# A change to a kernel

A Trainium2 kernel in Tile for eight cores. Each change is traced through the code before it is run; then its result is given, and at the end why.

## The reference

~~~python
import math
import jax, jax.numpy as jnp
from jax import lax
import numpy as np
D_MODEL = 1024
BATCH = 1
SEQ = 2048
DEPTH = 1
MIX_WIDTH = D_MODEL
CONV_WIDTH = MIX_WIDTH // 2
SSM_WIDTH = MIX_WIDTH - CONV_WIDTH
CONV_KERNEL = 31
SSM_GROUP = 16
SSM_GROUPS = SSM_WIDTH // SSM_GROUP
SSM_STATE = 64
IN_COLS = 2 * CONV_WIDTH + SSM_WIDTH
FFN_HIDDEN = ((8 * D_MODEL + 3 * 256 - 1) // (3 * 256)) * 256
DT_MIN = 1e-3
DT_MAX = 1e-1
NORM_EPS = 1e-6
kernel_name = "hybrid_conformer_s5_parallel_encoder"
def rms_norm(x, g):
    xf = x.astype(jnp.float32)
    y = xf * lax.rsqrt(jnp.mean(xf * xf, axis=-1, keepdims=True) + NORM_EPS)
    return (y * g.astype(jnp.float32)).astype(x.dtype)
def layer_norm(x, g, b):
    xf = x.astype(jnp.float32)
    mu = jnp.mean(xf, axis=-1, keepdims=True)
    var = jnp.mean(jnp.square(xf - mu), axis=-1, keepdims=True)
    y = (xf - mu) * lax.rsqrt(var + NORM_EPS)
    return (y * g.astype(jnp.float32) + b.astype(jnp.float32)).astype(x.dtype)
def depthwise_conv(h, w, b):
    c = h.shape[-1]
    y = lax.conv_general_dilated(
        h, w[:, None, :].astype(h.dtype), window_strides=(1,),
        padding=[(CONV_KERNEL // 2, CONV_KERNEL // 2)],
        dimension_numbers=("NWC", "WIO", "NWC"), feature_group_count=c)
    return y + b.astype(h.dtype)
def _linear_combine(e1, e2):
    a1, b1 = e1
    a2, b2 = e2
    return a2 * a1, a2 * b1 + b2
def s5_direction(u_c, a_re, a_im, log_dt, b_re, b_im, c_re, c_im, reverse):
    f32 = jnp.float32
    lam = lax.complex(a_re.astype(f32), a_im.astype(f32))
    dt = jnp.exp(log_dt.astype(f32))[:, None]
    a_bar = jnp.exp(lam * dt)
    b_bar = ((a_bar - 1.0) / lam)[:, :, None] * lax.complex(b_re.astype(f32), b_im.astype(f32))
    bu = jnp.einsum("blgh,gph->blgp", u_c, b_bar)
    a_seq = jnp.broadcast_to(a_bar, (1, u_c.shape[1]) + a_bar.shape)
    _, states = lax.associative_scan(_linear_combine, (a_seq, bu), reverse=reverse, axis=1)
    c_mat = lax.complex(c_re.astype(f32), c_im.astype(f32))
    return jnp.real(jnp.einsum("blgp,ghp->blgh", states, c_mat))
def s5_mixer(u, a_re, a_im, log_dt, b_re, b_im, c_re, c_im, d_skip, glu_w, glu_b):
    bsz, length, _ = u.shape
    uf = u.astype(jnp.float32).reshape(bsz, length, SSM_GROUPS, SSM_GROUP)
    u_c = uf.astype(jnp.complex64)
    y_fwd = s5_direction(u_c, a_re[0], a_im[0], log_dt[0], b_re[0], b_im[0], c_re[0], c_im[0], False)
    y_bwd = s5_direction(u_c, a_re[1], a_im[1], log_dt[1], b_re[1], b_im[1], c_re[1], c_im[1], True)
    y = (y_fwd + y_bwd).reshape(bsz, length, SSM_WIDTH) + d_skip.astype(jnp.float32) * uf.reshape(bsz, length, SSM_WIDTH)
    z = jax.nn.gelu(y)
    z = z * jax.nn.sigmoid(z @ glu_w.astype(jnp.float32) + glu_b.astype(jnp.float32))
    return z.astype(u.dtype)
def setup_float32(seed: int = 0) -> dict:
    key = jax.random.key(0)
    ks = jax.random.split(key, 24)
    f32 = jnp.float32
    L2 = (DEPTH, 2)
    def nrm(k, shape, scale):
        return jax.random.normal(k, shape, f32) * scale
    def gain(k, shape):
        return 1.0 + 0.05 * jax.random.normal(k, shape, f32)
    n_idx = jnp.arange(SSM_STATE, dtype=f32)
    a_im_base = jnp.broadcast_to(math.pi * n_idx, L2 + (SSM_GROUPS, SSM_STATE))
    return {
        "x": jax.random.normal(ks[0], (BATCH, SEQ, D_MODEL), f32),
        "mix_norm_pre": gain(ks[1], (DEPTH, D_MODEL)),
        "mix_norm_post": gain(ks[2], (DEPTH, D_MODEL)),
        "w_in": nrm(ks[3], (DEPTH, D_MODEL, IN_COLS), D_MODEL ** -0.5),
        "conv_dw_w": nrm(ks[4], (DEPTH, CONV_KERNEL, CONV_WIDTH), CONV_KERNEL ** -0.5),
        "conv_dw_b": nrm(ks[5], (DEPTH, CONV_WIDTH), 0.02),
        "conv_ln_g": gain(ks[6], (DEPTH, CONV_WIDTH)),
        "conv_ln_b": nrm(ks[7], (DEPTH, CONV_WIDTH), 0.02),
        "ssm_a_re": -0.5 + 0.01 * jax.random.normal(ks[8], L2 + (SSM_GROUPS, SSM_STATE), f32),
        "ssm_a_im": a_im_base + 0.01 * jax.random.normal(ks[9], L2 + (SSM_GROUPS, SSM_STATE), f32),
        "ssm_log_dt": jax.random.uniform(ks[10], L2 + (SSM_GROUPS,), f32, math.log(DT_MIN), math.log(DT_MAX)),
        "ssm_b_re": nrm(ks[11], L2 + (SSM_GROUPS, SSM_STATE, SSM_GROUP), (2 * SSM_GROUP) ** -0.5),
        "ssm_b_im": nrm(ks[12], L2 + (SSM_GROUPS, SSM_STATE, SSM_GROUP), (2 * SSM_GROUP) ** -0.5),
        "ssm_c_re": nrm(ks[13], L2 + (SSM_GROUPS, SSM_GROUP, SSM_STATE), (2 * SSM_STATE) ** -0.5),
        "ssm_c_im": nrm(ks[14], L2 + (SSM_GROUPS, SSM_GROUP, SSM_STATE), (2 * SSM_STATE) ** -0.5),
        "ssm_d": nrm(ks[15], (DEPTH, SSM_WIDTH), 1.0),
        "ssm_glu_w": nrm(ks[16], (DEPTH, SSM_WIDTH, SSM_WIDTH), SSM_WIDTH ** -0.5),
        "ssm_glu_b": nrm(ks[17], (DEPTH, SSM_WIDTH), 0.02),
        "w_out": nrm(ks[18], (DEPTH, MIX_WIDTH, D_MODEL), MIX_WIDTH ** -0.5),
        "ffn_norm_pre": gain(ks[19], (DEPTH, D_MODEL)),
        "ffn_norm_post": gain(ks[20], (DEPTH, D_MODEL)),
        "ffn_w_gate": nrm(ks[21], (DEPTH, D_MODEL, FFN_HIDDEN), D_MODEL ** -0.5),
        "ffn_w_up": nrm(ks[22], (DEPTH, D_MODEL, FFN_HIDDEN), D_MODEL ** -0.5),
        "ffn_w_down": nrm(ks[23], (DEPTH, FFN_HIDDEN, D_MODEL), FFN_HIDDEN ** -0.5),
    }
def reference_float32(x, mix_norm_pre, mix_norm_post, w_in, conv_dw_w, conv_dw_b, conv_ln_g, conv_ln_b,
              ssm_a_re, ssm_a_im, ssm_log_dt, ssm_b_re, ssm_b_im, ssm_c_re, ssm_c_im, ssm_d,
              ssm_glu_w, ssm_glu_b, w_out, ffn_norm_pre, ffn_norm_post, ffn_w_gate, ffn_w_up,
              ffn_w_down):
    for layer in range(DEPTH):
        h = rms_norm(x, mix_norm_pre[layer])
        proj = h @ w_in[layer]
        conv_val = proj[..., :CONV_WIDTH]
        conv_gate = proj[..., CONV_WIDTH:2 * CONV_WIDTH]
        u = proj[..., 2 * CONV_WIDTH:]
        c = conv_val * jax.nn.sigmoid(conv_gate)
        c = depthwise_conv(c, conv_dw_w[layer], conv_dw_b[layer])
        c = jax.nn.silu(layer_norm(c, conv_ln_g[layer], conv_ln_b[layer]))
        s = s5_mixer(u, ssm_a_re[layer], ssm_a_im[layer], ssm_log_dt[layer], ssm_b_re[layer],
                     ssm_b_im[layer], ssm_c_re[layer], ssm_c_im[layer], ssm_d[layer],
                     ssm_glu_w[layer], ssm_glu_b[layer])
        mixed = jnp.concatenate([c, s.astype(c.dtype)], axis=-1) @ w_out[layer]
        x = x + rms_norm(mixed, mix_norm_post[layer])
        h = rms_norm(x, ffn_norm_pre[layer])
        f = (jax.nn.silu(h @ ffn_w_gate[layer]) * (h @ ffn_w_up[layer])) @ ffn_w_down[layer]
        x = x + rms_norm(f, ffn_norm_post[layer])
    return x
_drawn_inputs = setup_float32
def setup_float32(seed=0):
    import zlib
    import numpy as np
    out = dict(_drawn_inputs(seed))
    spreads = {}
    factors = {'conv_ln_b': 4.017,
     'ssm_a_re': 200.0,
     'ssm_glu_b': 8.0,
     'ssm_a_im': 34.608,
     'ssm_log_dt': 37.296,
     'ssm_b_re': 48.248,
     'ssm_b_im': 48.28,
     'ssm_c_re': 47.488,
     'ssm_c_im': 48.432}
    for name, (base, spread) in spreads.items():
        noise = np.random.default_rng([zlib.crc32(name.encode()), seed]).standard_normal(out[name].shape)
        drawn = base * np.exp(spread * noise) if base else spread * noise
        out[name] = __import__('jax').numpy.asarray(drawn.astype(out[name].dtype))
    for name, factor in factors.items():
        out[name] = (out[name] * factor).astype(out[name].dtype)
    return out
def setup_inputs():
    return {k: jnp.asarray(v).astype(jnp.bfloat16) for k, v in setup_float32(0).items()}
def reference(**inputs):
    out = reference_float32(**{k: v.astype(jnp.float32) for k, v in inputs.items()})
    return jax.tree.map(lambda v: v.astype(jnp.bfloat16), out)
~~~

## The kernel

This version passes the check below. Parts that the changes do not touch are left out, as marked.

~~~python
import contextlib
import numpy as np
import ml_dtypes
import concourse.bass as bass
import concourse.tile as tile
from concourse import mybir
from concourse.libnrt import PhysicalAddress, get_dma_mask_from_physical, logical_to_physical_core_id
F32 = mybir.dt.float32
BF16 = mybir.dt.bfloat16
ALU = mybir.AluOpType
ACTF = mybir.ActivationFunctionType
NB = 2
T = 8 * NB
NC = 2048 // T
NK = T + 1 + NC
EPS = 1e-6
TWO_PI = 2.0 * np.pi
SIN_SCALE = 6.283185
MAGIC = 1.5 * 2.0 ** 23
def input_shard_spec():
    return {}
def kernel(tc, ins, outs):
    nc = tc.nc
    out = outs[0]
    PE, DVE, ACT, POOL = nc.tensor, nc.vector, nc.scalar, nc.gpsimd
# ... lines 26 to 31 left out
    kk_np = np.tile(np.concatenate([np.arange(T + 1), T * np.arange(NC)]).astype(np.float32)[None], (128, 1))
    consts_np = np.concatenate([ident_np, mask8_np, shift_np, kk_np], axis=1).astype(ml_dtypes.bfloat16)
    NCON = consts_np.shape[1]
    consts_d = nc.inline_tensor(consts_np, name="consts_d")
    sync_dep = mybir.DependencyInfo(mybir.DependencyClass.Sync, mybir.DependencyReason.SCHED_ONLY)
    def after(load, inst):
        tc.add_manual_dep(load.ins, inst.ins.name, sync_dep, reason="keeps the DMA engines free for a send")
    with tc.sbuf_pool(name="sb", bufs=1) as sb, \
# ... lines 40 to 44 left out
        def bank(dt=F32, cols=512):
            return psp.tile([128, cols], dt, name="ps", tag="ps")
        def slow(eng, out_, in_):
            return eng.dma_start(out=out_, in_=in_, allow_slow_non_contiguous=True)
        def chan_vec(name, n, behind=None):
            t_ = sb.tile([128, n], BF16, name="v_" + name)
            ld = slow(nc.sync, t_[:], ins[name][0].rearrange("(k p) -> p k", p=128))
            if behind is not None:
                after(ld, behind)
            return t_
        def chan_load(name, pat, behind):
            t_ = sb.tile([128, 4], BF16, name="v_" + name)
            after(slow(nc.sync, t_[:], ins[name][0].rearrange(pat, c=4)), behind)
            return t_
        QO, QN = 16, 48
        QW = QN + 15
        T0 = ea.tile([8, QW, 8], BF16, name="T0")
# ... lines 62 to 66 left out
        consts = sb.tile([128, NCON], BF16, name="consts")
# ... lines 68 to 73 left out
        X = sb.tile([128, 2, 1024], BF16, name="X")
# ... lines 75 to 79 left out
        def win_load(sec, parts=2):
            win[sec] = ea.tile([128, 8, 512], BF16, name=f"win{sec}")
            for h in range(parts):
                win_half(sec, h)
        def win_half(sec, h):
            ks = slice(4 * h, 4 * h + 4)
            return nc.sync.dma_start(out=win[sec][:, ks], in_=winv[:, ks, sec:sec + 512])
        win_u = [ea.tile([128, 4, 512], BF16, name=f"win_u{i}") for i in range(2)]
        def win_u_load(i):
            nc.sync.dma_start(out=win_u[i][:], in_=winv[:, 4 * i:4 * i + 4, 1024:1536])
        a_raw = sb.tile([128, 2, 4], BF16, name="a_raw")
        ldt = sb.tile([128, 4], BF16, name="ldt")
        Bt = ea.tile([128, 2, 4, 16], BF16, name="Bt")
        Crow = ea.tile([128, 2, 64], BF16, name="Crow")
# ... lines 94 to 104 left out
        half_pi = sb.tile([128, 1], F32, name="half_pi")
        POOL.memset(half_pi[:], float(np.pi / 2))
        mhalf = sb.tile([128, 2], F32, name="mhalf")
        POOL.memset(mhalf[:], -0.5)
        mask8f = sb.tile([128, 8], F32, name="mask8f")
        POOL.tensor_copy(out=mask8f[:], in_=mask8)
        ones = sb.tile([128, 128], BF16, name="ones")
# ... lines 112 to 123 left out
        dc0 = sb.tile([16, 4], BF16, name="dc0")
# ... lines 125 to 128 left out
        Tq = ea.tile([128, QN, 8], BF16, name="Tq")
        cbias = sb.tile([128, 4], BF16, name="cbias")
# ... lines 131 to 137 left out
        junk = sb.tile([128, 1024], BF16, name="junk")
        def rstd_of(ss, parts, eps, name):
            r = wk.tile([128, 1], F32, name="rs_" + name)
            m = wk.tile([128, 1], F32, name="rm_" + name)
            if parts == 2:
                DVE.scalar_tensor_tensor(out=m[:], in0=ss[:, 0:1], scalar=eps, in1=ss[:, 1:2],
                                         op0=ALU.add, op1=ALU.add)
            else:
                DVE.tensor_scalar(out=m[:], in0=ss[:, 0:1], scalar1=eps, scalar2=None, op0=ALU.add)
            POOL.tensor_tensor(out=r[:], in0=m[:], in1=mhalf[:, 0:1], op=ALU.pow)
            return r
        def square_sum(src, ss, i, j=0):
            ACT.activation(out=junk[:, j:j + src.shape[-1]], in_=src, func=ACTF.Square, scale=1.0 / 32,
                           accum_out=ss[:, i:i + 1])
        def diagonal(r):
            d = wk.tile([128, 128], BF16, name="dgx")
            DVE.tensor_scalar(out=d[:], in0=ident, scalar1=r[:, 0:1], scalar2=None, op0=ALU.mult)
            return d
        def transposed(xs, d):
            pt = (bank(), bank())
            for k in range(8):
                PE.matmul(pt[k // 4][:, k % 4 * 128:(k % 4 + 1) * 128], lhsT=xs[:, k * 128:(k + 1) * 128], rhs=d[:],
                          start=True, stop=True)
            return pt
        def evacuate_v(pt, dst, t, g):
            DVE.tensor_tensor(out=dst[:, 0:4, t * 128:(t + 1) * 128],
                              in0=pt[0][:, 0:512].rearrange("p (k n) -> p k n", k=4),
                              in1=g[:, 0:4].unsqueeze(2).to_broadcast([128, 4, 128]), op=ALU.mult)
        def evacuate_a(pt, dst, t, gf):
            for k in range(4, 8):
                ACT.activation(out=dst[:, k, t * 128:(t + 1) * 128], in_=pt[1][:, (k - 4) * 128:(k - 3) * 128],
                               func=ACTF.Copy, scale=gf[:, k:k + 1])
        def evacuate(pt, dst, t, g, gf):
            evacuate_v(pt, dst, t, g)
            evacuate_a(pt, dst, t, gf)
        def warm(n):
            wb = bank()
            for _ in range(n):
                PE.matmul(wb[:], lhsT=ident, rhs=consts[:, 0:512], start=True, stop=True)
        warm(7)
        gpre_f = sb.tile([128, 8], F32, name="gpre_f")
        hT = ea.tile([128, 8, 256], BF16, name="hT")
        sqs = [sb.tile([128, 2], F32, name=f"sqx{t}") for t in range(2)]
        npar = [0]
        def par(n=4, nm=None):
            npar[0] += 1
            return sb.tile([128, n], F32, name=nm or f"par{npar[0]}")
        def tt(o, a, b, op, eng=DVE):
            eng.tensor_tensor(out=o, in0=a, in1=b, op=op)
        def ts(o, a, s1, s2, o0, o1=None, eng=DVE):
            if o1 is None:
                eng.tensor_scalar(out=o, in0=a, scalar1=s1, scalar2=None, op0=o0)
            else:
                eng.tensor_scalar(out=o, in0=a, scalar1=s1, scalar2=s2, op0=o0, op1=o1)
        are, aim = a_raw[:, 0, :], a_raw[:, 1, :]
        xr, th, trn, rnd, fr, afr, sh, ch, lm, tmp, den = (par() for _ in range(11))
        mag = ea.tile([128, 4, T + 1], F32, name="mag")
        ang = ea.tile([128, 4, NK], F32, name="ang")
        angr = ea.tile([128, 4, NK], F32, name="angr")
        absa = ea.tile([128, 4, NK], F32, name="absa")
        Sn = ea.tile([128, 4, T + 1], F32, name="Sn")
        Cs = ea.tile([128, 4, T + 1], F32, name="Cs")
        Cb = ea.tile([128, 4, NC], BF16, name="Cb")
        S2 = ea.tile([128, 4, 2, NC], BF16, name="S2")
# ... lines 202 to 205 left out
        dt_ = sb.tile([128, 4], F32, name="dt_")
        rst = []
        junk_v = sb.tile([128, 512], BF16, name="junk_v")
# ... lines 209 to 221 left out
        ACT.preload_act_table_set("silu_and_others")
        ts(trn[:], trn[:], float(1.0 / TWO_PI), None, ALU.mult)
        dgs.append(diagonal(rst[1]))
        ts(rnd[:], trn[:], MAGIC, -MAGIC, ALU.add, ALU.add)
# ... lines 226 to 240 left out
        uT = ea.tile([128, 4, 256], BF16, name="uT")
        cT = ea.tile([128, 4, 256], BF16, name="cT")
        U = ea.tile([128, 4, 256], BF16, name="U")
        Cc = ea.tile([128, 4, 256], BF16, name="Cc")
        ZS = ea.tile([128, 4, 256], BF16, name="ZS")
        CS = ea.tile([128, 4, 256], BF16, name="CS")
        Zr = ea.tile([128, 4, 256], BF16, name="Zr")
        Cr = ea.tile([128, 4, 256], BF16, name="Cr")
        A2A = "R (S h) c n -> S (R h) c n"
        def win_cols(k, sec, ct):
            if sec == 1024:
                return win_u[k // 4][:, k % 4, ct * 128:(ct + 1) * 128]
            return win[sec][:, k, :].rearrange("p (a q c) -> p a c q", a=4, c=2)[:, ct // 2, ct % 2]
        with tc.collective(replica_groups=groups, shared_outs=[U[:], Cc[:], Zr[:], Cr[:]], sems=6) as cc:
            s_u, s_c, s_c3, s_d, s_z, s_k = cc.sems
            def exchange_halves(dst, src, sem, cts=slice(0, 4)):
                inc = 0
                for b in range(2):
                    r_ = slice(b * 64, b * 64 + 64)
                    inc += cc.remote_dma_broadcast_einops(dst[r_, cts], src[r_, cts], remote_sem=sem, rearrange=A2A, sizes={"h": 8})
                cc.wait_inc(sem, inc, acquire=[dst[:, cts]])
                return cc.last_trigger
            def exchange(dst, src, sem, cts=slice(0, 4)):
                inc = cc.remote_dma_broadcast_einops(dst[:, cts], src[:, cts], remote_sem=sem, rearrange=A2A, sizes={"h": 16})
                cc.wait_inc(sem, inc, acquire=[dst[:, cts]])
                return cc.last_trigger
            XS = ea.tile([128, 4, 2, NC + 2], BF16, name="XS")
            POOL.memset(XS[:, :, :, 0:1], 0.0)
            POOL.memset(XS[:, :, :, NC + 1:NC + 2], 0.0)
            CM = ea.tile([128, 8, 3, 16, 8], BF16, name="CM")
            def conv_matrix(e):
                w_ = Tq[:, :, e].rearrange("p (d t) -> p d t", t=16)[:, :, ::-1]
                POOL.tensor_tensor(out=CM[:, e], in0=w_.unsqueeze(3).to_broadcast([128, 3, 16, 8]),
                                   in1=mask8.unsqueeze(1).unsqueeze(1).to_broadcast([128, 3, 16, 8]), op=ALU.mult)
# ... lines 275 to 282 left out
            Pr = ea.tile([128, 4, T + 1], F32, name="Pr")
            Pi = ea.tile([128, 4, T + 1], F32, name="Pi")
            E1, q1, q2, w1, w2 = par(), par(), par(), par(8), par(8)
            cq2 = sb.tile([128, 2, 4], F32, name="cq2")
# ... lines 287 to 306 left out
            PrE = ea.tile([128, 4, T + 1, 16], BF16, name="PrE")
            PiE = ea.tile([128, 4, T + 1, 16], BF16, name="PiE")
            bq = ea.tile([128, 4, 2, 2, 16], BF16, name="bq")
            bt = [ea.tile([128, 2, 4, 16], F32, name=f"bt{i}") for i in range(2)]
# ... lines 311 to 316 left out
            def spread(d, P_, E_, copy):
                copy(out=E_[:, 2 * d:2 * d + 2], in_=P_[:, 2 * d:2 * d + 2].unsqueeze(3).to_broadcast([128, 2, T + 1, 16]))
            S5 = [128, 2, 2, T, 16]
            def product(o_, d, x, E_, q, w_, sel, eng=DVE):
                tt(o_[:, x], E_[:, 2 * d + x, sel].unsqueeze(1).to_broadcast([128, 2, T, 16]),
                   q[:, 2 * d + x, w_].unsqueeze(2).to_broadcast([128, 2, T, 16]), ALU.mult, eng)
# ... lines 323 to 326 left out
            tB1 = ea.tile(S5, BF16, name="tB1")
            product(tB1, 1, 0, PiE, bq, 1, slice(0, T), POOL)
            up_ = [bank() for _ in range(4)]
            def u_part(ct, ks, ts_=slice(0, 256)):
                for k in ks:
                    PE.matmul(up_[ct][:, ts_], lhsT=win_cols(k, 1024, ct), rhs=hT[:, k, ts_],
                              start=(k == 0 and ts_.start == 0), stop=(k == 7), skip_group_check=True)
# ... lines 334 to 345 left out
            gluw = ea.tile([128, 4, 512], BF16, name="gluw")
            wout = ea.tile([128, 8, 1024], BF16, name="wout")
            gpost = sb.tile([128, 1024], BF16, name="gpost")
            def wout_conv(a, behind):
                ld = nc.sync.dma_start(out=wout[a * 64:a * 64 + 64, 0:4, :].rearrange("q (b c) j -> q b c j", b=2),
                                       in_=ins["w_out"][0, 0:512].rearrange("(a b q c) j -> a q b c j", a=2, b=2, c=2)[a])
                after(ld, behind)
# ... lines 353 to 359 left out
            def conv_vec(name):
                t_ = sb.tile([128, 4], BF16, name="v_" + name)
                for a in range(2):
                    after(slow(nc.sync, t_[a * 64:a * 64 + 64].rearrange("q (b c) -> q b c", b=2),
                               ins[name][0].rearrange("(a b q c) -> a q b c", a=2, b=2, c=2)[a]), t_u)
                return t_
            cln_g, cln_b = conv_vec("conv_ln_g"), conv_vec("conv_ln_b")
            glu_b = chan_load("ssm_glu_b", "(c q) -> q c", t_u)
# ... lines 368 to 370 left out
            HC = (5, 5, 6, 6)
            wgc, wuc = [None] * 4, [None] * 4
            def ffn_tiles(i, pool):
                c0, c1 = sum(HC[:i]) * 128, sum(HC[:i + 1]) * 128
                wgc[i] = pool.tile([128, 8, c1 - c0], BF16, name=f"wg{i}", tag=f"wg{i}")
                wuc[i] = pool.tile([128, 8, c1 - c0], BF16, name=f"wu{i}", tag=f"wu{i}")
            def ffn_load(i, which, ks=slice(0, 8), behind=None):
                c0, c1 = sum(HC[:i]) * 128, sum(HC[:i + 1]) * 128
                w_, v_ = (wgc, wgv) if which == 0 else (wuc, wuv)
                ld = nc.sync.dma_start(out=w_[i][:, ks], in_=v_[:, ks, c0:c1])
                if behind is not None:
                    after(ld, behind)
            GT, OT = ([ea.tile([128, 2, 2, T, 16], BF16, name=f"{nm}{d}") for d in range(2)] for nm in ("GT", "OT"))
            def table(dst, d, q, sel, op, eng=DVE, tB=None):
                tA = wk.tile(S5, BF16, name="tA")
                made = tB is not None
                tB = tB if made else wk.tile(S5, BF16, name="tB")
                for x in range(2):
                    product(tA, d, x, PrE, q, 0, sel, eng)
                if not made:
                    for x in range(2):
                        product(tB, d, x, PiE, q, 1, sel, eng)
                tt(dst[d][:], tA[:], tB[:], op, eng)
            rev = slice(T - 1, None, -1)
            rr = ea.tile([128, 2, 2, 2, NC], F32, name="rr")
            G = [ea.tile([128, 2, NB, 128], BF16, name=f"G{x}") for x in range(4)]
            def g_part(x):
                p = bank(BF16, 2 * NB * 128)
                for ri in range(2):
                    for i in range(NB):
                        o = (ri * NB + i) * 128
                        PE.transpose(p[:, o:o + 128], GT[x // 2][:, x % 2, ri, 8 * i:8 * i + 8, :].rearrange("p k h -> p (k h)"), ident)
                ACT.copy(out=G[x][:].rearrange("p a b c -> p (a b c)"), in_=p[:])
# ... lines 404 to 407 left out
            def gate(ct, j, sec, ks=range(8)):
                for k in ks:
                    for a in range(2):
                        o = j * 256 + a * 128
                        for b in range(2):
                            PE.matmul(gp[ct][b * 64:b * 64 + 64, o:o + 128], lhsT=win_cols(k, sec, 4 * a + ct),
                                      rhs=hT[:, k, b::2], start=(k == 0 and a == 0), stop=(k == 7), tile_position=(0, b * 64),
                                      skip_group_check=True)
            tgs = [None] * 4
            def gate_tanh(ct):
                tg = ea.tile([128, 256], F32, name=f"tg{ct}")
                ACT.activation(out=tg[:], in_=gp[ct][:, 0:256], func=ACTF.Tanh, scale=0.5)
                tgs[ct] = tg
# ... lines 421 to 432 left out
            cq = ea.tile([128, 4, 2, 2, 16], BF16, name="cq")
# ... lines 434 to 437 left out
            def spread_decay(cp):
                POOL.tensor_copy(out=rr[:, cp].rearrange("p d r m -> p d (r m)"),
                                 in_=mag[:, cp::2, T:T + 1].to_broadcast([128, 2, 2 * NC]))
            spread_decay(0)
            ts(cq[:, :, 0, 1], cq[:, :, 1, 0], -1.0, None, ALU.mult, eng=POOL)
            POOL.tensor_copy(out=cq[:, :, 1, 1], in_=cq[:, :, 0, 0])
            Dd = ea.tile([16, 4, 16], BF16, name="Dd")
# ... lines 445 to 456 left out
            Vs = ea.tile([128, 2, 2, 2, NC], BF16, name="Vs")
# ... lines 458 to 471 left out
            for cp in range(2):
                for d in range(2):
                    vv = vbs[cp][:, 2 * d * NC:(2 * d + 2) * NC].rearrange("p (r m) -> p r m", r=2)
                    ACT.copy(out=Vs[:, cp, d], in_=vv if d == 0 else vv[:, :, ::-1])
            Vm = ea.tile([128, 2, 2, 2, NC], BF16, name="Vm")
            Vt = ea.tile([128, 2, 2, 2, NC], BF16, name="Vt")
            zz = ea.tile([128, 2, 2, 2, NC], BF16, name="zz")
# ... lines 479 to 482 left out
            def demodulate(cp):
                tt(Vm[:, cp], Vs[:, cp], coef[cp][0], ALU.mult)
                tt(Vt[:, cp], Vs[:, cp, :, ::-1, :], coef[cp][1], ALU.mult)
                tt(Vm[:, cp], Vm[:, cp], Vt[:, cp], ALU.add)
            def scan(cp):
                DVE.tensor_tensor_scan(out=fl(zz[:, cp]), data0=fl(rr[:, cp]), data1=fl(Vm[:, cp]), initial=0.0,
                                       op0=ALU.mult, op1=ALU.add)
            def modulate(cp):
                tt(Vm[:, cp], zz[:, cp], coef[cp][0], ALU.mult)
                tt(Vt[:, cp], zz[:, cp, :, ::-1, :], coef[cp][1], ALU.mult)
                tt(XS[:, cp, :, 1:NC + 1], Vm[:, cp, 0], Vt[:, cp, 0], ALU.subtract)
                tt(XS[:, 2 + cp, :, NC:0:-1], Vm[:, cp, 1], Vt[:, cp, 1], ALU.subtract)
            def value(ct):
                gate(ct, 1, 0)
            def gated(ct):
                DVE.scalar_tensor_tensor(out=cT[:, ct, :], in0=tgs[ct][:], scalar=1.0, in1=gp[ct][:, 256:512],
                                         op0=ALU.add, op1=ALU.mult)
            w = (NB - 1) * 128
            def m_part(cp):
                mp = [bank(), bank()]
                for d in range(2):
                    x = 2 * d + cp
                    gblk = slice(T - 8, T) if d == 0 else slice(0, 8)
                    oblk = slice(0, T - 8) if d == 0 else slice(8, T)
                    for ri in range(2):
                        for c2 in range(2):
# ... lines 509 to 518 left out
            for d in range(2):
                for ct in range(4):
                    x, c2 = 2 * d + ct // 2, ct % 2
                    pr = slice(c2 * 64, c2 * 64 + 64)
                    blk = slice(T - 8, T) if d == 0 else slice(0, 8)
                    o = x * 16
                    for ri in range(2):
# ... lines 526 to 529 left out
            KL = ea.tile([128, 2, 64], BF16, name="KL")
# ... lines 531 to 538 left out
            def conv_matrices(hs):
                for h in hs:
                    w_ = Tq[:, :, 5:8].rearrange("p (d t) e -> p e d t", t=16)[:, :, :, ::-1]
                    ACT.activation(out=CM[:, 5:8, :, :, h], in_=w_, func=ACTF.Copy, scale=mask8f[:, h:h + 1])
# ... lines 543 to 545 left out
            M = ea.tile([128, 4, 2 * NB - 1, 128], BF16, name="M")
# ... lines 547 to 574 left out
            lngf = sb.tile([128, 2, 4], F32, name="lngf")
            POOL.tensor_copy(out=lngf[:, 0], in_=cln_g[:])
            POOL.tensor_copy(out=lngf[:, 1], in_=cln_b[:])
            gbh = sb.tile([128, 4], F32, name="gbh")
            ts(gbh[:], glu_b[:], 0.5, None, ALU.mult, eng=POOL)
            gfpre_f = sb.tile([128, 8], F32, name="gfpre_f")
            POOL.tensor_copy(out=gfpre_f[:], in_=gf_pre[:])
# ... lines 582 to 591 left out
            for cp in range(2):
                for d in range(2):
                    x = 2 * d + cp
                    off = 0 if d == 0 else 2
                    for ri in range(2):
                        for i in range(NB):
# ... lines 598 to 607 left out
            def conv(ct):
                p = bank()
                for b in range(2):
                    for n_, d in enumerate((0, -1, 1)):
                        lo, hi = max(0, -d), 128 - max(0, d)
                        for a in range(2):
                            PE.matmul(p[a * 64:a * 64 + 64, b * 128 + lo:b * 128 + hi],
                                      lhsT=CM[:, 4 * a + ct, d + 1, 8 * b:8 * b + 8, :].rearrange("p t h -> p (t h)"),
                                      rhs=Cc[:, ct, a * 128 + lo + d:a * 128 + hi + d], start=(n_ == 0), stop=(n_ == 2),
                                      tile_position=(0, a * 64), skip_group_check=True)
                ACT.activation(out=CS[:, ct, :].rearrange("p (m b) -> p b m", b=2),
                               in_=p[:, 0:256].rearrange("p (b m) -> p b m", b=2), func=ACTF.Identity, scale=0.5, bias=cbias[:, ct:ct + 1])
# ... lines 620 to 628 left out
            for n in (64, 32):
                q = 128 // n
                gfpp[n] = sb.tile([128, 1024 // q], BF16, name=f"gfpp{n}")
# ... lines 632 to 637 left out
            xc = ea.tile([128, 4, 256], BF16, name="xc", tag="uT")
            sq = ea.tile([128, 4, 256], BF16, name="sq", tag="cT")
            Zh = ea.tile([128, 4, 256], BF16, name="Zh", tag="Vt")
            for cp in range(2):
                ts(Zh[:, 2 * cp:2 * cp + 2], Zr[:, 2 * cp:2 * cp + 2], 0.5, None, ALU.mult)
            mixs = ea.tile([128, 4, 256], BF16, name="mixs", tag="Cc")
            mixc = ea.tile([128, 4, 256], BF16, name="mixc", tag="U")
            def glu(jt):
                p = bank()
                for ct in range(4):
                    PE.matmul(p[:, 0:256], lhsT=gluw[:, ct, jt * 128:(jt + 1) * 128],
                              rhs=Zr[:, ct, :], start=(ct == 0), stop=(ct == 3))
                gth = ea.tile([128, 256], BF16, name=f"gth{jt}", tag=f"tg{jt}")
                ACT.activation(out=gth[:], in_=p[:, 0:256], func=ACTF.Tanh, scale=0.5, bias=gbh[:, jt:jt + 1])
                return gth
            def glu_mul(jt, gth):
                DVE.scalar_tensor_tensor(out=mixs[:, jt, :], in0=gth[:], scalar=1.0, in1=Zh[:, jt, :],
                                         op0=ALU.add, op1=ALU.mult)
            mo = [[bank() for _ in range(2)] for _ in range(2)]
            def wout_part(t, k0, k1, hfs=range(2)):
                for hf, k in [(hf, k) for hf in hfs for k in range(k0, k1)]:
                    mx = mixs if k < 4 else mixc
                    PE.matmul(mo[t][hf][:], lhsT=mx[:, k % 4, t * 128:(t + 1) * 128],
                              rhs=wout[:, (k + 4) % 8, hf * 512:(hf + 1) * 512], start=(k == 0), stop=(k == 7))
            mups, vaps, lrps, vrs = ([None] * 2 for _ in range(4))
            tok = [slice(0, 128), slice(128, 256)]
            def mean(t):
                mups[t] = bank()
                for ct in range(4):
                    PE.matmul(mups[t][:, 0:128], lhsT=ones[:], rhs=Cr[:, ct, tok[t]], start=(ct == 0), stop=(ct == 3))
            def centre(t):
                mu = wk.tile([128, 128], BF16, name="mu")
                DVE.tensor_copy(out=mu[:], in_=mups[t][:, 0:128])
                tt(xc[:, :, tok[t]], Cr[:, :, tok[t]], mu[:].unsqueeze(1).to_broadcast([128, 4, 128]), ALU.subtract)
            def squares(t):
                tt(sq[:, :, tok[t]], xc[:, :, tok[t]], xc[:, :, tok[t]], ALU.mult)
            def variance(t):
                vaps[t] = bank()
                for ct in range(4):
                    PE.matmul(vaps[t][:, 0:1], lhsT=sq[:, ct, tok[t]], rhs=ones[:, 0:1], start=(ct == 0), stop=(ct == 3))
                va = wk.tile([128, 1], F32, name="va")
                vrs[t] = wk.tile([128, 1], BF16, name="vr")
                ts(va[:], vaps[t][:, 0:1], EPS, None, ALU.add)
                POOL.tensor_tensor(out=vrs[t][:], in0=va[:], in1=mhalf[:, 0:1], op=ALU.pow)
            def row_rstd(t):
                lrps[t] = bank()
                PE.matmul(lrps[t][:, 0:128], lhsT=vrs[t][:].to_broadcast([128, 128]), rhs=ident, start=True, stop=True)
                for hf in range(2):
                    cs2 = slice(2 * hf, 2 * hf + 2)
                    tt(xc[:, cs2, tok[t]], xc[:, cs2, tok[t]], lrps[t][:, 0:128].unsqueeze(1).to_broadcast([128, 2, 128]), ALU.mult)
                    if t == 0 or hf == 0:
                        for ct in (2 * hf, 2 * hf + 1):
                            ACT.activation(out=mixc[:, ct, tok[t]], in_=xc[:, ct, tok[t]], func=ACTF.Silu,
                                           scale=lngf[:, 0, ct:ct + 1], bias=lngf[:, 1, ct:ct + 1])
                    else:
                        for ct in (2 * hf, 2 * hf + 1):
                            ts(xc[:, ct, tok[t]], xc[:, ct, tok[t]], lngf[:, 0, ct:ct + 1], lngf[:, 1, ct:ct + 1], ALU.mult, ALU.add)
                        ACT.activation(out=mixc[:, cs2, tok[t]], in_=xc[:, cs2, tok[t]], func=ACTF.Silu)
            def columns_x():
                pt = bank()
                for k in range(4, 8):
                    PE.matmul(pt[:, (k - 4) * 128:(k - 3) * 128], lhsT=X[:, 0, k * 128:(k + 1) * 128],
                              rhs=ident, start=(k == 4), stop=False, skip_group_check=True)
                return pt
            def columns_m(pt):
                d = diagonal(r1[0])
                for k in range(4, 8):
                    PE.matmul(pt[:, (k - 4) * 128:(k - 3) * 128], lhsT=gpb[0][:, k * 128:(k + 1) * 128],
                              rhs=d[:], start=False, stop=(k == 7), skip_group_check=True)
            def half_residual(t, hf):
                DVE.scalar_tensor_tensor(out=X1[:, t, HS[hf]], in0=gpb[t][:, HS[hf]], scalar=r1[t][:, 0:1],
                                         in1=X[:, t, HS[hf]], op0=ALU.mult, op1=ALU.add)
            def columns(t, ks):
                pt = bank(BF16, 1024)
                for k in ks:
                    PE.transpose(pt[:, k % 4 * 128:(k % 4 + 1) * 128], X1[:, t, k * 128:(k + 1) * 128], ident)
                return pt
            def gained(t):
                for hf in range(2):
                    square_sum(mo[t][hf][:], sums[t][0], hf, hf * 512)
                DVE.tensor_tensor(out=gpb[t][:, HS[0]], in0=mo[t][0][:], in1=gpost[:, HS[0]], op=ALU.mult)
                r1[t] = rstd_of(sums[t][0], 2, EPS, "p")
                DVE.tensor_tensor(out=gpb[t][:, HS[1]], in0=mo[t][1][:], in1=gpost[:, HS[1]], op=ALU.mult)
            gths = [glu(jt) for jt in range(4)]
            for jt in range(3):
                glu_mul(jt, gths[jt])
            ACT.preload_act_table_set("silu_and_others")
            mean(0)
            mean(1)
            centre(0)
            glu_mul(3, gths[3])
            squares(0)
            centre(1)
            wout_part(0, 0, 3)
            variance(0)
            squares(1)
            wout_part(0, 3, 4)
            wout_part(1, 0, 2, [0])
            variance(1)
            row_rstd(0)
            wout_part(1, 2, 4, [0])
            wout_part(1, 0, 2, [1])
            row_rstd(1)
            wout_part(1, 2, 4, [1])
            wout_part(0, 4, 8)
            wout_part(1, 4, 8, [0])
            xts = columns_x()
            wout_part(1, 4, 6, [1])
            HS = [slice(0, 512), slice(512, 1024)]
            sums = [[wk.tile([128, 2], F32, name=nm) for nm in ("pss", "ssn")] for t in range(2)]
            X1 = sb.tile([128, 2, 1024], BF16, name="X1")
            gpb = [sb.tile([128, 1024], BF16, name=f"gpb{t}") for t in range(2)]
            r1, r2 = [None] * 2, [None] * 2
            gained(0)
            columns_m(xts)
            half_residual(0, 0)
            wout_part(1, 6, 8, [1])
            xts = (columns(0, range(4)), xts)
        early_stack.close()
        la = late_stack.enter_context(tc.sbuf_pool(name="la", bufs=1, reuse_waits="tile"))
        for i in (2, 3):
            ffn_tiles(i, la)
            ffn_load(i, 0)
            ffn_load(i, 1)
        wd = la.tile([128, 22, 1024], BF16, name="wd")
        for i in range(2):
            nc.sync.dma_start(out=wd[:, i * 11:(i + 1) * 11, :], in_=wdv[:, i * 11:(i + 1) * 11, :])
        NS = 5
        hid = la.tile([128, 22, 256], BF16, name="hid")
        hps = {}
        def up_gate(ht, ns):
            p = hps.setdefault(ht, None) or bank()
            hps[ht] = p
            ci = next(i for i in range(4) if ht < sum(HC[:i + 1]))
            ho = ht - sum(HC[:ci])
            for j, w_ in enumerate((wgc[ci], wuc[ci])):
                for k in range(8):
                    PE.matmul(p[:, j * 256 + ns.start:j * 256 + ns.stop], lhsT=w_[:, k, ho * 128:(ho + 1) * 128],
                              rhs=h2T[:, k, ns], start=(k == 0), stop=(k == 7))
        def hidden(ht):
            p = hps[ht]
            sg = wk.tile([128, 256], F32, name="sg")
            DVE.tensor_tensor(out=sg[:], in0=p[:, 0:256], in1=R2[:], op=ALU.mult)
            ACT.activation(out=sg[:], in_=sg[:], func=ACTF.Silu)
            DVE.tensor_tensor(out=hid[:, ht, :], in0=sg[:], in1=p[:, 256:512], op=ALU.mult)
        h2T = la.tile([128, 8, 256], BF16, name="h2T")
        def residual_squares(t):
            for hf in range(2):
                square_sum(X1[:, t, HS[hf]], sums[t][1], hf, hf * 512)
        evacuate_a(xts, h2T, 0, gfpre_f)
        evacuate_v(xts, h2T, 0, gf_pre)
        gained(1)
        half_residual(1, 0)
        half_residual(1, 1)
        for ht in range(NS):
            hps[ht] = bank()
        def up_gate_k(ht, k):
            for jj, w_ in enumerate((wgc[0], wuc[0])):
                PE.matmul(hps[ht][:, jj * 256:jj * 256 + 128], lhsT=w_[:, k, ht * 128:(ht + 1) * 128],
                          rhs=h2T[:, k, 0:128], start=(k == 4 and jj == 0), stop=(k == 3), skip_group_check=True)
        for hts in (range(NS - 1), (NS - 1,)):
            for k in (4, 5):
                for ht in hts:
                    up_gate_k(ht, k)
        for k in (6, 7, 0, 1, 2, 3):
            for ht in range(NS):
                up_gate_k(ht, k)
            if k == 1:
                pt = (columns(1, range(4)), columns(1, range(4, 8)))
        evacuate(pt, h2T, 1, gf_pre, gfpre_f)
        residual_squares(1)
        half_residual(0, 1)
        residual_squares(0)
        ones_1 = la.tile([128, 128], BF16, name="ones_1")
        POOL.memset(ones_1[:], 1.0)
        R2 = la.tile([128, 256], F32, name="R2")
        dg = [[la.tile([128, 128], BF16, name=f"dg{t}{i}") for i in range(2)] for t in range(2)]
        r2c = la.tile([128, 2], F32, name="r2c")
        for t in range(2):
            r2[t] = rstd_of(sums[t][1], 2, EPS, "n")
            DVE.tensor_scalar(out=dg[t][0][:], in0=ident, scalar1=r2[t][:, 0:1], scalar2=None, op0=ALU.mult)
            DVE.scalar_tensor_tensor(out=dg[t][1][:], in0=ident, scalar=r2[t][:, 0:1], in1=dg[t][0][:],
                                     op0=ALU.mult, op1=ALU.subtract)
            DVE.tensor_copy(out=r2c[:, t:t + 1], in_=r2[t][:])
        def row_scales():
            rb = bank()
            for t in range(2):
                for i in range(2):
                    PE.matmul(rb[:, t * 128:(t + 1) * 128], lhsT=ones_1[:], rhs=dg[t][i][:], start=(i == 0), stop=(i == 1))
            ACT.copy(out=R2[:], in_=rb[:, 0:256])
        for ht in range(NS):
            up_gate(ht, slice(128, 256))
        row_scales()
        for ht in range(NS):
            hidden(ht)
        for ht in range(NS, 22):
            up_gate(ht, slice(0, 256))
            hidden(ht)
        ACT.preload_act_table_set("sqrt_and_others")
        eps_t = sb.tile([128, 1], F32, name="eps_t")
        POOL.memset(eps_t[:], EPS)
        pairs = {}
        for n in (64, 32):
            q = 128 // n
            pairs[n] = sb.tile([128, 128], BF16, name=f"pairs{n}")
            for c in range(q):
                o = slice(c * n, (c + 1) * n)
                POOL.tensor_copy(out=pairs[n][:, o], in_=ident[:, 0:n])
                for c2 in range(1, q):
                    POOL.tensor_tensor(out=pairs[n][:, o], in0=pairs[n][:, o], in1=ident[:, c2 * n:(c2 + 1) * n], op=ALU.add)
        pairs_f = sb.tile([128, 128], F32, name="pairs_f")
        POOL.tensor_copy(out=pairs_f[:], in_=pairs[32][:])
        pieces = [(0, 64), (64, 64), (128, 64), (192, 32), (224, 32)]
        NP = len(pieces)
        X1p = [la.tile([128, 8 * n], BF16, name=f"X1p{b}") for b, (_, n) in enumerate(pieces)]
        r2p = la.tile([128, NP], F32, name="r2p")
        for b, (t0, n) in enumerate(pieces):
            ph = slice(t0 % 128, t0 % 128 + n)
            for c in range(128 // n):
                o = slice(c * n, (c + 1) * n)
                nc.sync.dma_start(out=X1p[b][o, :], in_=X1[ph, t0 // 128, c * 8 * n:(c + 1) * 8 * n])
                slow(POOL, r2p[o, b:b + 1], r2c[ph, t0 // 128:t0 // 128 + 1])
        r2q = la.tile([128, NP], F32, name="r2q")
        finp = [la.tile([128, 8 * n], BF16, name=f"finp{b}") for b, (_, n) in enumerate(pieces)]
        everyp = [sb.tile([128, 8, 8 * n] if b + 1 < NP else [128, 2, 1024], BF16, name=f"everyp{b}", tag=("wg0", "wu0", "wg1", "wu1", "everyp4")[b])
                  for b, (_, n) in enumerate(pieces)]
        with tc.collective(replica_groups=groups, shared_outs=[e_[:] for e_ in everyp], sems=2 * NP) as cc:
            def to_root(dst, src, sems, rows=None):
                for arm in tc.SwitchCoreId([mybir.EngineType.Pool], n=128):
                    rank = arm.logical % 8
                    phys = [logical_to_physical_core_id(arm.logical - rank + r, arm.node_id_4) for r in range(8)]
                    masks = [get_dma_mask_from_physical(p_, phys[0]) for p_ in phys]
                    root = PhysicalAddress.from_phys(phys[0], node_id=arm.node_id_4)
                    if rows is None:
                        moves = [(dst[:, rank, :], src)]
                    else:
                        o = rank % 4 * rows
                        moves = [(dst[o:o + rows, rank // 4, c * 8 * rows:(c + 1) * 8 * rows], src[c * rows:(c + 1) * rows, :])
                                 for c in range(128 // rows)]
                    for d_, s_ in moves:
                        cc.remote_dma(d_, s_, remote_sem=sems[rank // 4], pid=root.pnc,
                                      routing_id=root.rid, dma_engine_mask=masks[rank])
                    if rank == 0:
                        for i in range(2):
                            cc.wait_inc(sems[i], len(moves) * sum(m_.bit_count() for m_ in masks[4 * i:4 * i + 4]),
                                        acquire=[dst[:, 4 * i:4 * i + 4, :] if rows is None else dst[:, i, :]])
            def down(b, ks):
                t0, n = pieces[b]
                for k in ks:
                    for c in range(128 // n):
                        PE.matmul(fps[b][c * n:(c + 1) * n, 0:8 * n], lhsT=hid[:, k, t0:t0 + n],
                                  rhs=wd[:, k, c * 8 * n:(c + 1) * 8 * n], start=(k == 0), stop=(k == 21),
                                  tile_position=(0, c * n))
            def store(b, part):
                t0, n = pieces[b]
                q = 128 // n
                ov = out[0, 8 * t0:8 * (t0 + n), :].rearrange("(p r) f -> p r f", r=8)
                eng, reg = ((nc.sync, pid), (POOL, pid_g))[part]
                if b + 1 == NP:
                    with tc.If(reg == 0):
                        eng.dma_start(out=out[0, 8 * t0:8 * (t0 + n), :].rearrange("(p hi lo) f -> hi lo p f", hi=2, lo=4)[part],
                                      in_=everyp[b][:, part, :])
                    return
                ranks = (slice(0, 4), slice(4, 8)) if n == 64 else (slice(0, 8),)
                columns = range(q) if n == 64 else range(2 * part, 2 * part + 2)
                with tc.If(reg == 0):
                    for rs_ in ranks:
                        for c in columns:
                            eng.dma_start(out=ov[:, rs_, c * 8 * n:(c + 1) * 8 * n],
                                          in_=everyp[b][c * n:(c + 1) * n, rs_, :])
            fps = [bank() for b in range(NP)]
            down(0, range(22))
            for b, (t0, n) in enumerate(pieces):
                fp = fps[b][:, 0:8 * n]
                ssp = wk.tile([128, 1], F32, name="ssp")
                ACT.activation(out=r2q[:, b:b + 1], in_=r2p[:, b:b + 1], func=ACTF.Square)
                square_sum(fp, ssp, 0)
                halves = [ssp]
                if b + 1 < NP:
                    halves = [wk.tile([128, 1], BF16, name=f"half{i}") for i in range(2)]
                    DVE.tensor_copy(out=halves[0][:], in_=ssp[:])
                    tt(halves[1][:], ssp[:], halves[0][:], ALU.subtract)
                if b + 1 < NP:
                    down(b + 1, range(8))
                sp_ = bank()
                for i, part in enumerate(halves):
                    PE.matmul(sp_[:, 0:1], lhsT=(pairs[n] if b + 1 < NP else pairs_f)[:], rhs=part[:],
                              start=(i == 0), stop=(i + 1 == len(halves)))
                rmp = wk.tile([128, 1], F32, name="rmp")
                rp = wk.tile([128, 1], F32, name="rp")
                ACT.activation(out=rmp[:], in_=sp_[:, 0:1], func=ACTF.Sqrt, scale=r2q[:, b:b + 1], bias=eps_t[:])
                tpp = la.tile([128, 512], F32, name="tpp", bufs=2)
                DVE.scalar_tensor_tensor(out=tpp[:, 0:8 * n], in0=fp, scalar=r2p[:, b:b + 1], in1=gfpp[n][:],
                                         op0=ALU.mult, op1=ALU.mult)
                DVE.reciprocal(out=rp[:], in_=rmp[:])
                DVE.scalar_tensor_tensor(out=finp[b][:], in0=tpp[:, 0:8 * n], scalar=rp[:, 0:1], in1=X1p[b][:],
                                         op0=ALU.mult, op1=ALU.add)
                if b + 1 < NP:
                    down(b + 1, range(8, 22))
                to_root(everyp[b], finp[b][:], cc.sems[2 * b:2 * b + 2], None if b + 1 < NP else n)
                store(b, 0)
                if b + 1 == NP:
                    store(NP - 2, 1)
                    store(NP - 1, 1)
~~~

## The check

Each version is built for the chip and then run in the instruction-level simulator with its race detector on. The run must end, and the outputs must be finite and agree with the reference within bounds. A version can fail by a data race, a semaphore race, a deadlock, NaN or inf, wrong values, a read of memory that it has not written, or a refusal by the build. The simulator fills memory that was never written with NaN and refuses most reads of bytes that still belong to an earlier tile. Tile gives a tile its slot at its first write; tiles of one tag take their slots in the order in which the code first writes them, while other ready work may be reordered; a deadlock over slots is found when the kernel is built.

## Change 1, to the kernel above

~~~diff
--- before.py
+++ after.py
@@ -859,7 +859,7 @@
                 slow(POOL, r2p[o, b:b + 1], r2c[ph, t0 // 128:t0 // 128 + 1])
         r2q = la.tile([128, NP], F32, name="r2q")
         finp = [la.tile([128, 8 * n], BF16, name=f"finp{b}") for b, (_, n) in enumerate(pieces)]
-        everyp = [sb.tile([128, 8, 8 * n] if b + 1 < NP else [128, 2, 1024], BF16, name=f"everyp{b}", tag=("wg0", "wu0", "wg1", "wu1", "everyp4")[b])
+        everyp = [sb.tile([128, 8, 8 * n] if n == 64 else [128, 2, 1024], BF16, name=f"everyp{b}", tag=("wg0", "wu0", "wg1", "wu1", "everyp4")[b])
                   for b, (_, n) in enumerate(pieces)]
         with tc.collective(replica_groups=groups, shared_outs=[e_[:] for e_ in everyp], sems=2 * NP) as cc:
             def to_root(dst, src, sems, rows=None):
@@ -893,16 +893,13 @@
                 q = 128 // n
                 ov = out[0, 8 * t0:8 * (t0 + n), :].rearrange("(p r) f -> p r f", r=8)
                 eng, reg = ((nc.sync, pid), (POOL, pid_g))[part]
-                if b + 1 == NP:
-                    with tc.If(reg == 0):
+                with tc.If(reg == 0):
+                    if n == 32:
                         eng.dma_start(out=out[0, 8 * t0:8 * (t0 + n), :].rearrange("(p hi lo) f -> hi lo p f", hi=2, lo=4)[part],
                                       in_=everyp[b][:, part, :])
-                    return
-                ranks = (slice(0, 4), slice(4, 8)) if n == 64 else (slice(0, 8),)
-                columns = range(q) if n == 64 else range(2 * part, 2 * part + 2)
-                with tc.If(reg == 0):
-                    for rs_ in ranks:
-                        for c in columns:
+                        return
+                    for rs_ in (slice(0, 4), slice(4, 8)):
+                        for c in range(q):
                             eng.dma_start(out=ov[:, rs_, c * 8 * n:(c + 1) * 8 * n],
                                           in_=everyp[b][c * n:(c + 1) * n, rs_, :])
             fps = [bank() for b in range(NP)]
@@ -934,7 +931,7 @@
                                          op0=ALU.mult, op1=ALU.add)
                 if b + 1 < NP:
                     down(b + 1, range(8, 22))
-                to_root(everyp[b], finp[b][:], cc.sems[2 * b:2 * b + 2], None if b + 1 < NP else n)
+                to_root(everyp[b], finp[b][:], cc.sems[2 * b:2 * b + 2], None if n == 64 else n)
                 store(b, 0)
                 if b + 1 == NP:
                     store(NP - 2, 1)
~~~

### Trace

**Step 1. The hunks in order.**
- Hunk 1: the `everyp` shape test becomes `n == 64`. Only piece 3, `(192, 32)`, changes: `[128, 8, 256]` becomes `[128, 2, 1024]`, still under tag `wu1`.
- Hunk 2: `store` takes the `hi lo` path whenever `n == 32`, with the test and a `return` moved inside `tc.If`. The remaining path covers `n == 64` only.
- Hunk 3: `to_root` gets `rows=32` for piece 3 instead of `None`. This touches `everyp[3]`, `finp[3]` and `cc.sems[6:8]`.

**Step 2. Does the new tile fit its slot?** The list gives b=0,1,2 `[128, 8, 512]`, and b=3,4 `[128, 2, 1024]`. The old piece 3 held 8 × 256 × 2 = 4096 bytes per partition, and the new one holds 2 × 1024 × 2 = 4096. The slot `wu1` belongs to `pool.tile([128, 8, c1 - c0], BF16, ...)` with `HC[1] = 5`, so 8 × 640 × 2 = 10240 bytes. The slot is unchanged, and the tag sequence (`wu1`, then `everyp3`) is unchanged too. No space question arises.

**Step 3. Do the sends cover the tile exactly?** With `rows=32`, `o = rank % 4 * rows` and the moves are `dst[o:o + rows, rank // 4, c * 8 * rows:(c + 1) * 8 * rows]` from `src[c * rows:(c + 1) * rows, :]`, for c in `range(128 // 32)`, four of them.
- Rank 0: c=0 sends `finp[3][0:32, 0:256]` to `dst[0:32, 0, 0:256]`; c=3 sends `[96:128]` to `dst[0:32, 0, 768:1024]`.
- Rank 3: o=96, `dst[96:128, 0, ...]`.
- Rank 5: o=32, slice 1, `dst[32:64, 1, ...]`.
- Rank 7: o=96, slice 1, `dst[96:128, 1, ...]`.

`finp[3]` is `[128, 256]`, so each source is `[32, 256]`, as is each destination. Eight ranks cover four blocks of 32 rows times two slices, each with all 1024 columns: no hole and no overlap. Partitions are selected through dim 0 on both sides, which is the rule the Trainium skill's DMA page gives for SBUF-side patterns.

**Step 4. Is the data in the layout the moves assume?** `down` writes `fps[b][c * n:(c + 1) * n, 0:8 * n]` from `wd[:, k, c * 8 * n:(c + 1) * 8 * n]`. For n=32, partitions c·32 to c·32+31 hold tokens 192–223 and columns c·256 to c·256+255. `finp[3]` is made from that elementwise with `X1p[3]`, loaded in the same order by `X1[ph, t0 // 128, c * 8 * n:(c + 1) * 8 * n]`. Moving block c to columns c·256 is therefore right. The last piece's `pairs_f` and single `halves` still follow `b + 1 < NP`; piece 3 keeps the split halves and `pairs[32]`, untouched by the layout of its destination.

**Step 5. Do the waits match the increments?** Each move passes `remote_sem=sems[rank // 4]`. Ranks 0–3 raise `sems[0]` and ranks 4–7 raise `sems[1]`, four times each. The root waits for `len(moves) * sum(m_.bit_count() ...)` over the matching four masks, where `len(moves)` is now 4. If a mask has m bits, the old wait was the sum of m over four ranks, and the new is four times that, as are the increments. Could the wait be met by part of the data? The total is the sum of all participating engines' increments for all sixteen sends in the group, and the Trainium skill says of a DMA's completion that only the full count means all data has landed. The wait asks for the full count.

Could another piece feed it? The slice is `cc.sems[2 * b:2 * b + 2]`, which is 6 and 7 for b=3, and 8 and 9 for b=4, out of `sems=2 * NP` = 10. No index is shared.

**Step 6. What is acquired, and does it cover the reads?** With rows set, `acquire=[dst[:, 4 * i:4 * i + 4, :] if rows is None else dst[:, i, :]]` gives `dst[:, 0, :]` and `dst[:, 1, :]`. Had `rows` stayed `None`, `rank` would have indexed a dimension of 2; the third hunk's test `n == 64` agrees with the first hunk's, so that mismatch does not occur. `store(3, 0)` reads `everyp[3][:, 0, :]`, entirely under the first acquire; `store(3, 1)` reads `[:, 1, :]`, entirely under the second. Both halves were written by exactly the ranks each semaphore counts.

**Step 7. Does the store put rows where they belong?** The output rows are 8·192 = 1536 to 1791, viewed as `(p hi lo) f -> hi lo p f`, with hi=2, lo=4, so p=32. Element `[part, lo, p]` is row 1536 + 8p + 4·part + lo. The source partition is lo·32 + p, filled by rank 4·part + lo with its token 192 + p.

The removed branch used `(p r)` with r the rank, giving row 1536 + 8p + rank. These are identical: rank 5, token 200 (p=8) goes to row 1605 both ways. The shapes are `[4, 32, 1024]` against `[128, 1024]`, equal in element count and order. All 256 rows are covered once: part 0 on SP, part 1 on Pool.

**Step 8. Are both parts still called?** After each piece comes `store(b, 0)`; at the end come `store(NP - 2, 1)` and `store(NP - 1, 1)`, thus (3,1) and (4,1). For n=64 only part 0 is called, and the remaining path writes two rank slices times `range(q)` = 2 columns, the same four transfers as before. The old `columns` split for n=32 is gone and is no longer reached.

Does the `return` inside the `with` leave the conditional open? Python runs the context's exit on return, so the block closes with its single DMA inside.

**Step 9. Remote writes into a reused slot.** Peers write the root's `wu1` slot, which earlier held up-projection weights read by `up_gate`. The tile is declared in `shared_outs=[e_[:] for e_ in everyp]`, still as a whole, so the region announced has the same bytes. On the source side, `finp[3]` is a distinct tile from `finp[4]` and is not rewritten, so four sends may remain in flight.

**Step 10. Extra Pool work.** Each core issues three more moves in piece 3. The pieces then send 1, 1, 1, 4 and 4 times. The pool waits for piece 3 in the root come after its own moves (`for d_, s_ in moves` precedes `if rank == 0`). Peers have no wait in this arm, so no cycle appears: root waits on peers, and the peers' piece-3 sends depend only on their own computation. The internals of `remote_dma` and its descriptor capacity are not shown; these moves have the same size as the last piece's.

**Step 11. Weighing.** Allocation, transfer, wait and store all switch together on `n == 64` or `n == 32`. The riskiest access is the Pool and SP reading of `everyp[3][:, part, :]` after split sends; it is closed by the count `len(moves) * sum(...)` with `acquire` of `dst[:, i, :]`. The forecast is that it passes; the remaining doubt lies in unseen behaviour of the added remote sends.

Verdict before the run: it passes the check (chance of passing: 91 in 100).

### Result

The version passed the check.

## Why change 1 passed

A near version gave wrong values:

~~~text
AssertionError: relative error 3.537592e-01 > 2e-2
assert 0.35375917461658063 < 0.02
~~~

From that version to this one:

~~~diff
--- before.py
+++ after.py
@@ -848,5 +848,5 @@
         pairs_f = sb.tile([128, 128], F32, name="pairs_f")
         POOL.tensor_copy(out=pairs_f[:], in_=pairs[32][:])
-        pieces = [(0, 64), (64, 64), (128, 32), (160, 32), (192, 32), (224, 32)]
+        pieces = [(0, 64), (64, 64), (128, 64), (192, 32), (224, 32)]
         NP = len(pieces)
         X1p = [la.tile([128, 8 * n], BF16, name=f"X1p{b}") for b, (_, n) in enumerate(pieces)]
@@ -860,5 +860,5 @@
         r2q = la.tile([128, NP], F32, name="r2q")
         finp = [la.tile([128, 8 * n], BF16, name=f"finp{b}") for b, (_, n) in enumerate(pieces)]
-        everyp = [sb.tile([128, 8, 8 * n] if b + 1 < NP else [128, 2, 1024], BF16, name=f"everyp{b}", tag=("wg0", "wu0", "wg1", "wu1", "everyp4", "everyp5")[b])
+        everyp = [sb.tile([128, 8, 8 * n] if n == 64 else [128, 2, 1024], BF16, name=f"everyp{b}", tag=("wg0", "wu0", "wg1", "wu1", "everyp4")[b])
                   for b, (_, n) in enumerate(pieces)]
         with tc.collective(replica_groups=groups, shared_outs=[e_[:] for e_ in everyp], sems=2 * NP) as cc:
@@ -894,14 +894,11 @@
                 ov = out[0, 8 * t0:8 * (t0 + n), :].rearrange("(p r) f -> p r f", r=8)
                 eng, reg = ((nc.sync, pid), (POOL, pid_g))[part]
-                if b + 1 == NP:
-                    with tc.If(reg == 0):
+                with tc.If(reg == 0):
+                    if n == 32:
                         eng.dma_start(out=out[0, 8 * t0:8 * (t0 + n), :].rearrange("(p hi lo) f -> hi lo p f", hi=2, lo=4)[part],
                                       in_=everyp[b][:, part, :])
-                    return
-                ranks = (slice(0, 4), slice(4, 8)) if n == 64 else (slice(0, 8),)
-                columns = range(q) if n == 64 else range(2 * part, 2 * part + 2)
-                with tc.If(reg == 0):
-                    for rs_ in ranks:
-                        for c in columns:
+                        return
+                    for rs_ in (slice(0, 4), slice(4, 8)):
+                        for c in range(q):
                             eng.dma_start(out=ov[:, rs_, c * 8 * n:(c + 1) * 8 * n],
                                           in_=everyp[b][c * n:(c + 1) * n, rs_, :])
@@ -935,5 +932,5 @@
                 if b + 1 < NP:
                     down(b + 1, range(8, 22))
-                to_root(everyp[b], finp[b][:], cc.sems[2 * b:2 * b + 2], None if b + 1 < NP else n)
+                to_root(everyp[b], finp[b][:], cc.sems[2 * b:2 * b + 2], None if n == 64 else n)
                 store(b, 0)
                 if b + 1 == NP:
~~~

The break that the near version shows is a half store that nobody issues. For `n == 32` one call of `store` writes only half of a piece: `part` 0 stores ranks 0–3 and `part` 1 ranks 4–7, through `everyp[b][:, part, :]`. The loop itself calls only `store(b, 0)`; after the last piece come `store(NP - 2, 1)` and `store(NP - 1, 1)`. So only the last two pieces get `part` 1. With `(128, 64), (192, 32), (224, 32)` and `NP` 5 those are pieces 3 and 4, exactly the two with n = 32; the three 64-token pieces store everything in `part` 0.

The near version had `(128, 32), (160, 32), (192, 32), (224, 32)` and `NP` 6, so `part` 1 ran for pieces 4 and 5 only. For pieces 2 and 3, `columns = range(2 * part, 2 * part + 2)` stored columns 0–511 and never 512–1023, for output rows 1024–1535. That is 512 × 512 of 2048 × 1024 elements, one eighth. If those elements stay zero, the relative error is about √(1/8) = 0.3536; the message gives 0.3538.

The rule comes from the code: each piece whose store is split by `part` needs a call for both parts. The new `store` with the old six pieces, not run, would also leave pieces 2 and 3 without `part` 1.

On a chip. No chip run of this version is shown, and a pass in the simulator leaves that open.

The trace in hindsight. Step 8 decided it: it lists "(3,1) and (4,1)" and that n = 64 needs only part 0. Steps 3 to 7 recount correctly, including row 1605 for rank 5 and the fourfold increments.

Step 10 is false in "The pool waits for piece 3 in the root come after its own moves": `cc.wait_inc` on these `cc.sems`, without `block_collective`, itself puts no wait on Pool there. It declares the count, and the root's later accesses of the acquired `dst[:, i, :]` wait for it. The absence of a cycle does not rest on that order. The same step's claim that the peers' piece-3 sends "depend only on their own computation" is too strong, since peers also wait for a collective's ready signals.

Step 2's earlier use of `wu1` and step 9's slot reuse lean on left-out lines. The pass settles the doubt over the added sends in the simulator only.

To carry over. When a store is split into parts and the second part is called for fixed indices such as `NP - 2` and `NP - 1`, run the piece list by hand and check that every split piece gets each part.
